# A change to a kernel

A Trainium2 kernel in raw Bass. Each change is traced through the code before it is run; then its result is given, and at the end why.

## The inputs

From the reference program:

~~~python
D_MODEL = 2048
BATCH = 1
SEQ = 512
DEPTH = 1
DEC_BATCH = 8
DEC_SEQ = 4
PAST_LEN = 2048
PAGE_SIZE = 128
N_HEADS = 8
N_KV_HEADS = 4
Q_PER_KV = N_HEADS // N_KV_HEADS
HEAD_DIM = 64
ROT_DIM = HEAD_DIM // 4
ROPE_THETA = 500000.0
Q_BLOCK = 128
ATT_WIDTH = N_HEADS * 2 * HEAD_DIM
KV_WIDTH = N_KV_HEADS * 2 * HEAD_DIM
LRU_WIDTH = 1024
LRU_BLOCKS = 8
LRU_BLOCK_W = LRU_WIDTH // LRU_BLOCKS
CONV_W = 4
LRU_C = 8.0
N_KEYS = 128
N_EXPERTS = N_KEYS * N_KEYS
PEER_HEADS = 8
PEER_TOPK = 16
PEER_KEY_DIM = 256
PEER_HALF = PEER_KEY_DIM // 2
PEER_POS_BLOCK = 128
RMS_EPS = 1e-6
OFF_Q = ATT_WIDTH
OFF_K = OFF_Q + KV_WIDTH
OFF_V = OFF_K + KV_WIDTH
OFF_L = OFF_V + LRU_WIDTH
OFF_GA = OFF_L + D_MODEL
IN_WIDTH = OFF_GA + D_MODEL
kernel_name = 'hybrid_diffattn_rglru_peer_step'
F32 = jnp.float32
~~~

The reference program's inputs, by name, type and shape:

~~~text
x_prompt: float32 [1, 512, 2048]
x_sample: float32 [8, 4, 2048]
cache_k: float32 [1, 160, 128, 4, 128]
cache_v: float32 [1, 160, 128, 4, 128]
state_conv: float32 [1, 8, 3, 1024]
state_h: float32 [1, 8, 1024]
page_table: int32 [8, 16]
norm1_g: float32 [1, 2048]
w_in: float32 [1, 2048, 7168]
lambda_q1: float32 [1, 64]
lambda_k1: float32 [1, 64]
lambda_q2: float32 [1, 64]
lambda_k2: float32 [1, 64]
subln_g: float32 [1, 128]
conv_w: float32 [1, 4, 1024]
conv_b: float32 [1, 1024]
lru_wa: float32 [1, 8, 128, 128]
lru_ba: float32 [1, 1024]
lru_wx: float32 [1, 8, 128, 128]
lru_bx: float32 [1, 1024]
lru_lambda: float32 [1, 1024]
w_att_up: float32 [1, 1024, 2048]
w_lru_up: float32 [1, 1024, 2048]
w_out: float32 [1, 2048, 2048]
norm2_g: float32 [1, 2048]
peer_wq: float32 [1, 2048, 2048]
peer_k1: float32 [1, 128, 128]
peer_k2: float32 [1, 128, 128]
peer_u: float32 [1, 16384, 2048]
peer_v: float32 [1, 16384, 2048]
final_g: float32 [2048]
~~~

## The kernel

This version passes the check below. Parts that the changes do not touch are left out, as marked.

~~~python
from contextlib import ExitStack, contextmanager
import numpy as np
import concourse.bass as bass
from concourse import mybir
F32 = mybir.dt.float32
I32 = mybir.dt.int32
U32 = mybir.dt.uint32
ALU = mybir.AluOpType
ACT = mybir.ActivationFunctionType
AX = mybir.AxisListType
P = 128
D = 2048
DC = D // P
SEQ, NB, NT = 512, 8, 4
TB = SEQ // P
NS = NB * NT
T = SEQ + NS
HALF = T // 2
NH, NG, HD = 8, 4, 64
AC = NH
LW, LB = 1024, 8
CW = 4
PAST, PAGE = 2048, 128
# ... lines 24 to 28 left out
HC = 256
COL_Q, COL_K, COL_V, COL_L, COL_GA, COL_GL = 0, 1024, 1536, 2048, 3072, 5120
NEG = -1e30
C_ID, C_CAUSAL, C_NEW, C_COMB, C_CS, C_ISC, C_REP, C_IOTA, C_ONE, C_PAGE, C_SEL, C_TOK = (
    0, 128, 256, 384, 448, 528, 530, 562, 578, 706, 707, 723)
C_END = 727
def shape_constants():
# ... lines 36 to 39 left out
    bb, g, comp, r, t = p // 64, p // 16 % 4, p // 8 % 2, p // 4 % 2, p % 4
# ... lines 41 to 60 left out
class Steps:
    def __init__(self, eng, sem):
        self.eng, self.sem, self.base, self.n = eng, sem, 0, 0
    def did(self, ins):
        ins.then_inc(self.sem, 1)
        self.n += 1
        return ins
    def settle(self):
        self.eng.wait_ge(self.sem, self.base + self.n)
# ... lines 70 to 77 left out
def build_trunk(nc, io):
    with ExitStack() as ctx:
# ... lines 80 to 83 left out
        PS = ctx.enter_context(nc.psum_tensor("PS", [P, 8, 512], F32))
        def at(off, words, spec=None, **dims):
            assert off + words <= AREA
            v = area[:, off:off + words]
            return v.rearrange(spec, **dims) if spec else v
        W_AT, X_AT, A_AT, L_AT, M_AT = 0, 16384, 25088, 29440, 33792
        R_AT = M_AT + 8704
        K_AT = AREA - 1500
        W = at(W_AT, 16384, "p (s k n) -> p s k n", s=4, k=DC)
        xnT = at(X_AT, DC * T, "p (k t) -> p k t", k=DC)
        attT = at(A_AT, AC * T, "p (h t) -> p h t", h=AC)
        lruT = at(L_AT, LB * T, "p (n t) -> p n t", n=LB)
        mT = at(M_AT, DC * T, "p (k t) -> p k t", k=DC)
        const = at(K_AT, C_END)
        ident, causal = const[:, C_ID:C_ID + P], const[:, C_CAUSAL:C_CAUSAL + P]
# ... lines 99 to 109 left out
        csel = small(1)
# ... lines 111 to 125 left out
        steps_v = Steps(nc.vector, sem("vector_steps"))
        steps_g = Steps(nc.gpsimd, sem("pool_steps"))
        held = {e.engine: sem(f"held_{n}") for n, e in enumerate((nc.vector, nc.scalar, nc.gpsimd, nc.tensor, nc.sync))}
        def settle_apart(steps):
            wait_apart(steps.eng, steps.sem, steps.base + steps.n)
        def wait_apart(eng, s, value):
            eng.wait_ge(s, value)
            eng.sem_inc(held[eng.engine], 1)
        out_done = sem("out_done")
        outs = [0]
        def store(eng, dst, src):
            eng.dma_start(dst, src).then_inc(out_done, 16)
# ... lines 138 to 148 left out
        def transposed_norm(k, src, dstT, gcol):
            nbank = 4 * 5
            def squares(act):
                if k == 0:
                    act.wait_ge(s_spl[3], 1)
                for tb in range(5):
# ... lines 155 to 158 left out
                    act.activation(junk[:rows(tb), tb % 2, :], src[:rows(tb), tb, :], ACT.Square,
                                   accum_out=ssq[:rows(tb), tb:tb + 1]).then_inc(s_sq, 1)
# ... lines 161 to 172 left out
            def scale(v):
                v.wait_ge(s_sq, 5 * (k + 1))
                v.tensor_scalar(rstd, ssq, 1.0 / D, EPS, ALU.mult, ALU.add).then_inc(s_ms, 1)
# ... lines 176 to 201 left out
            return squares, evac_scalar, scale, scale_block, evac_vector, turn
# ... lines 203 to 207 left out
        def load_gates(sp_, a, n):
            for m, name in enumerate(("lru_wa", "lru_wx")):
                sp_.dma_start(wab[:, a, m, :], io[name].rearrange("l n i j -> (l n) i j")[n]).then_inc(s_wab[a], 16)
        squares, evac_scalar, scale, scale_block, evac_vector, turn = transposed_norm(0, xs, xnT, 0)
        xp = io["x_prompt"][0].rearrange("(b p) d -> b p d", p=P)
        xsm = io["x_sample"].rearrange("b t d -> (b t) d")
        with nc.Block() as block:
            @block.sync
            def _(sp_):
                for tb in range(5):
                    sp_.dma_start(xs[:rows(tb), tb, :], xp[tb] if tb < TB else xsm).then_inc(s_x[tb], 16)
                    if tb == 0:
                        sp_.dma_start(const, io["const"]).then_inc(s_const, 16)
# ... lines 221 to 228 left out
            def _(act):
# ... lines 230 to 232 left out
                for r, name in enumerate(("conv_b", "lru_ba", "lru_bx", "lru_lambda")):
                    act.dma_start(prm[36 + r:37 + r, :], io[name]).then_inc(s_prm, 16)
                for r, name in enumerate(("lambda_q1", "lambda_k1", "lambda_q2", "lambda_k2")):
# ... lines 236 to 240 left out
                act.activation(lam2, stats[:, 0:2], ACT.Exp).then_inc(s_lame, 1)
                evac_scalar(act)
            @block.vector
            def _(v):
                v.memset(ssq, 1.0).then_inc(s_spl[3], 1)
                scale(v)
                v.wait_ge(s_lamq, 64)
                for a in range(2):
                    ins = v.tensor_tensor_reduce(lamp[:, a, :], lamq[:, 2 * a, :], lamq[:, 2 * a + 1, :], 1.0, 0.0,
                                                 ALU.mult, ALU.add, stats[:, a:a + 1])
# ... lines 251 to 261 left out
            def _(pe):
                pe.wait_ge(s_const, 16)
                pe.wait_ge(s_prm, 16 * 10)
                pe.transpose(PS[:, 7, 0:33], gains[0:33, :], ident[0:33, 0:33]).then_inc(s_gT, 1)
                for n in range(LB):
                    ins = pe.transpose(PS[:, 6, 40 * n:40 * n + 40], prm[0:40, n * P:(n + 1) * P], ident[0:40, 0:40])
# ... lines 268 to 271 left out
        vn = at(41472, 5 * 512, "p (b n) -> p b n", b=5)
        xlP = at(44032, LB * 515, "p (n t) -> p n t", n=LB)
        xlS = at(48152, LB * NB * 7, "p (n b j) -> p n b j", n=LB, b=NB)
# ... lines 275 to 281 left out
        hx = at(A_AT + 3248, NB)
# ... lines 283 to 287 left out
        def b_t(ap):
            return ap.rearrange("p (b t) -> p b t", b=NB)
        with nc.Block() as block:
            @block.sync
            def _(sp_):
# ... lines 293 to 298 left out
                with sp_.Fori(1, 4) as i:
                    for a in range(2):
# ... lines 301 to 303 left out
                        for m, name in enumerate(("lru_wa", "lru_wx")):
# ... lines 305 to 308 left out
            def _(pe):
# ... lines 310 to 324 left out
                with pe.Fori(0, 4) as i:
                    for a in range(2):
# ... lines 327 to 337 left out
                        for m in range(2):
                            pe.matmul(PS[:, 6 + m, :], wab[:, a, m, :], xc[:, a, 0:SEQ], start=True, stop=True)
                            ins = pe.matmul(PS[:, m, 0:NS], wab[:, a, m, :], xc[:, a, SEQ:T], start=True, stop=True)
                        ins.then_inc(s_gate, 1)
            @block.scalar
            def _(act):
                act.wait_ge(s_spl[0], 1)
                act.activation(sp[:, 1, :], sp[:, 0, :], ACT.Exp, scale=-1.0).then_inc(s_spl[1], 1)
                for n in range(LB):
# ... lines 347 to 349 left out
                    act.activation(xlP[:, n, 3 + HALF:515], PS[:, (2 * n + 1) % 4, 0:SEQ - HALF], ACT.Copy)
                    act.activation(xlS[:, n, :, 3:7], b_t(PS[:, (2 * n + 1) % 4, SEQ - HALF:HALF]),
                                   ACT.Copy).then_inc(s_xle, 1)
                def turn2(i, v_part):
                    for a in range(2):
                        for tb in range(5):
                            k = 5 * a + tb
                            wait_apart(act, s_qkv, i * 10 + k + 1)
                            if v_part:
                                dst = vn[:rows(tb), tb, HC * a:HC * (a + 1)]
                            else:
                                dst = qk[:rows(tb), tb, bass.ds(i * 512 + HC * a, HC)]
                            act.activation(dst, PS[:rows(tb), 4 + k % 2, 0:HC], ACT.Copy).then_inc(s_qkve, 1)
                        act.wait_ge(s_gate, i * 2 + a + 1)
                        for m, dst in ((0, rg), (1, ig)):
                            act.activation(dst[:, a, 0:SEQ], PS[:, 6 + m, :], ACT.Sigmoid, bias=pnb[:, a, 5 + m:6 + m])
                            ins = act.activation(dst[:, a, SEQ:T], PS[:, m, 0:NS], ACT.Sigmoid,
                                                 bias=pnb[:, a, 5 + m:6 + m])
                        ins.then_inc(s_sig, 1)
                        act.wait_ge(s_la, i * 2 + a + 1)
                        act.activation(av, rg[:, a, :], ACT.Exp)
                        act.activation(th, rg[:, a, :], ACT.Tanh, scale=-1.0).then_inc(s_ab, 1)
# ... lines 372 to 378 left out
            def _(v):
# ... lines 380 to 382 left out
                steps_v.did(v.tensor_scalar(neglam, neglam, -LAM_INIT, None, ALU.add))
                steps_v.settle()
                steps_v.did(v.scalar_tensor_tensor(csel, const[:, C_ISC + 1:C_ISC + 2], neglam,
                                                   const[:, C_ISC:C_ISC + 1], ALU.mult, ALU.add))
                v.wait_ge(s_pt, 16)
                steps_v.did(v.tensor_tensor(ptm.rearrange("p (b g) -> p b g", b=NB), pt.rearrange("p (b g) -> p b g", b=NB),
                                            const[:, C_SEL:C_SEL + 16].unsqueeze(1).broadcast_to([P, NB, 16]), ALU.mult))
                steps_v.settle()
                steps_v.did(v.tensor_reduce(ptf[:, 0, :], ptm.rearrange("p (b g) -> p b g", b=NB), AX.X, ALU.add))
                steps_v.settle()
                steps_v.did(v.tensor_scalar(ptf[:, 1, :], ptf[:, 0, :], 16.0, const[:, C_PAGE:C_PAGE + 1],
                                            ALU.mult, ALU.add))
                steps_v.settle()
                steps_v.did(v.tensor_scalar(ptf[:, 2, :], ptf[:, 1, :], 1.0, None, ALU.add))
                steps_v.settle()
                steps_v.did(v.tensor_copy(rowidx[:, 0:NB], ptf[:, 1, :]))
                steps_v.did(v.tensor_copy(rowidx[:, NB:2 * NB], ptf[:, 2, :]))
# ... lines 400 to 405 left out
                steps_v.did(v.tensor_scalar(sp[:, 2, :], sp[:, 1, :], 2.0, None, ALU.add))
                steps_v.settle()
                steps_v.did(v.reciprocal(sp[:, 2, :], sp[:, 2, :]))
# ... lines 409 to 413 left out
                steps_v.did(v.tensor_scalar(sp[:, 4, :], sp[:, 3, :], 1.0 / 17, 1.0 / 15, ALU.mult, ALU.add))
                for k in range(13, 0, -2):
# ... lines 416 to 418 left out
                    steps_v.did(v.tensor_scalar(sp[:, 4, :], sp[:, 4, :], 1.0 / k, None, ALU.add))
# ... lines 420 to 422 left out
                steps_v.did(v.tensor_tensor(sp[:, 6, :], sp[:, 5, :], sp[:, 7, :], ALU.add))
# ... lines 424 to 427 left out
                v.tensor_copy(xlS[:, :, :, 0:3], prmT[:, :, 0:24].rearrange("p n (b j) -> p n b j", b=NB)).then_inc(s_pad, 1)
                v.wait_ge(s_pad, 1)
                v.wait_ge(s_xle, 16)
                with steps_v.loop(4, 2 * 19) as i:
                    for a in range(2):
# ... lines 433 to 436 left out
                        xs_in = [xlP[:, bass.ds(n, 1), j:j + SEQ] for j in range(CW)]
                        xs_smp = [xlS[:, bass.ds(n, 1), :, j:j + NT].rearrange("p a b t -> p (a b) t") for j in range(CW)]
                        oP, oS = xc[:, a, 0:SEQ].unsqueeze(1), b_t(xc[:, a, SEQ:T])
                        steps_v.did(v.tensor_scalar(oP, xs_in[0], pnb[:, a, 0:1], pnb[:, a, 4:5], ALU.mult, ALU.add))
                        steps_v.did(v.tensor_scalar(oS, xs_smp[0], pnb[:, a, 0:1], pnb[:, a, 4:5], ALU.mult, ALU.add))
                        for j in range(1, CW):
                            steps_v.settle()
                            if j < CW - 1:
                                steps_v.did(v.scalar_tensor_tensor(oP, xs_in[j], pnb[:, a, j:j + 1], oP, ALU.mult, ALU.add))
                                steps_v.did(v.scalar_tensor_tensor(oS, xs_smp[j], pnb[:, a, j:j + 1], oS, ALU.mult, ALU.add))
                            else:
                                v.scalar_tensor_tensor(oP, xs_in[j], pnb[:, a, j:j + 1], oP, ALU.mult, ALU.add)
                                v.scalar_tensor_tensor(oS, xs_smp[j], pnb[:, a, j:j + 1], oS, ALU.mult,
                                                       ALU.add).then_inc(s_xc, 1)
# ... lines 451 to 456 left out
                        v.scalar_tensor_tensor(th, uu, 1.0, th, ALU.add, ALU.mult).then_inc(s_tm, 1)
# ... lines 458 to 460 left out
                        steps_v.did(v.tensor_tensor_scan(lruT[:, bass.ds(n, 1), 0:SEQ].rearrange("p a t -> p (a t)"),
                                                         av[:, 0:SEQ], uu[:, 0:SEQ], 0.0, ALU.mult, ALU.add))
                        hs = lruT[:, bass.ds(n, 1), SEQ:T].rearrange("p a (b t) -> p (a b) t", b=NB)
                        aS, uS = b_t(av[:, SEQ:T]), b_t(uu[:, SEQ:T])
                        prev = prmT[:, bass.ds(n, 1), 24:32].rearrange("p a b -> p (a b)").unsqueeze(2)
                        for t in range(NT):
                            steps_v.did(v.tensor_tensor(hx.unsqueeze(2), aS[:, :, t:t + 1], prev, ALU.mult))
                            steps_v.settle()
                            ins = v.tensor_tensor(hs[:, :, t:t + 1], hx.unsqueeze(2), uS[:, :, t:t + 1], ALU.add)
                            if t < NT - 1:
# ... lines 471 to 476 left out
        qT = at(0, NH * T, "p (h t) -> p h t", h=NH)
        kT = at(4352, NG * T, "p (g t) -> p g t", g=NG)
# ... lines 479 to 483 left out
        with nc.Block() as block:
            @block.vector
            def _(v):
                v.tensor_copy(last[:, :, 0:24].rearrange("p n (b j) -> p n b j", b=NB), xlS[:, :, :, 4:7])
                v.tensor_copy(last[:, :, 24:32], lruT[:, :, SEQ + NT - 1:T:NT])
                v.tensor_copy(last[:, :, 32:35], xlP[:, :, 512:515])
                v.tensor_copy(last[:, :, 35:36], lruT[:, :, SEQ - 1:SEQ]).then_inc(s_last, 1)
                for tb in range(5):
# ... lines 492 to 494 left out
                    cs = const[:np_, C_CS + 16 * tb:C_CS + 16 * tb + 8].unsqueeze(1).broadcast_to([np_, 24, 8])
                    sn = const[:np_, C_CS + 16 * tb + 8:C_CS + 16 * tb + 16].unsqueeze(1).broadcast_to([np_, 24, 8])
# ... lines 497 to 499 left out
                    for m, (x, y) in enumerate(((t1, cs), (t2, sn), (t2, cs), (t1, sn))):
# ... lines 501 to 503 left out
                    v.tensor_tensor(t2, tmp[:, 2], tmp[:, 3], ALU.add).then_inc(s_rope, 1)
# ... lines 505 to 507 left out
            def _(pe):
                pe.wait_ge(s_last, 1)
                for n in range(LB):
                    ins = pe.transpose(PS[0:36, 4 + n // 4, (n % 4) * P:(n % 4 + 1) * P], last[:, n, :], ident)
                ins.then_inc(s_lastT, 1)
                for tb in range(5):
                    pe.wait_ge(s_rope, tb + 1)
                    for q in range(3):
# ... lines 516 to 518 left out
                        for j in range(4):
                            ins = pe.transpose(PS[:, n % 4, j * P:j * P + rows(tb)],
                                               qk[:rows(tb), tb, (4 * q + j) * P:(4 * q + j + 1) * P], ident[:rows(tb), :rows(tb)])
                        ins.then_inc(s_qkt, 1)
            @block.scalar
            def _(act):
                for tb in range(5):
                    for q in range(3):
                        n = 3 * tb + q
                        dst = qT[:, 4 * q:4 * q + 4, tb * P:tb * P + rows(tb)] if q < 2 else kT[:, :, tb * P:tb * P + rows(tb)]
                        act.wait_ge(s_qkt, n + 1)
                        act.activation(dst, PS[:, n % 4, :].rearrange("p (j t) -> p j t", j=4)[:, :, 0:rows(tb)],
                                       ACT.Copy).then_inc(s_qke, 1)
            @block.sync
            def _(sp_):
# ... lines 534 to 537 left out
                for tb in range(5):
                    store(sp_, vp[tb] if tb < TB else vs, vn[:rows(tb), tb, :])
                for tb in range(5):
                    sp_.wait_ge(s_rope, tb + 1)
                    store(sp_, kp[tb] if tb < TB else ks, qk[:rows(tb), tb, 1024:1536])
                sp_.wait_ge(s_lrow, 1)
                store(sp_, io["conv_sample"][0].rearrange("b j c -> (b j) c"), lastrows[0:24, :])
                store(sp_, io["h_sample"][0], lastrows[24:32, :])
                store(sp_, io["conv_prompt"][0, 0], lastrows[32:35, :])
                store(sp_, io["h_prompt"][0], lastrows[35:36, :])
                sp_.wait_ge(out_done, 16 * outs[0])
        pb = at(8064, 2 * 2 * SEQ, "p (b c k) -> p b c k", b=2, c=2)
        wTb = at(10112, 2 * SEQ, "p (b k) -> p b k", b=2)
        dg = at(11136, 2 * 2 * P, "p (b c k) -> p b c k", b=2, c=2)
        st = at(11648, 3 * 8, "p (b c) -> p b c", b=3)
        qbd = at(39008, NB * NG * 64, "p (b g c) -> p b g c", b=NB, g=NG)
        kTn = at(44032, NG * NS, "p (g t) -> p g t", g=NG)
        s_qbd = sem("q_blockdiag")
        s_S, s_nb, s_p, s_dg = sem("scores"), sem("neg_max"), sem("exp"), sem("diagonals")
        s_wt, s_wte, s_pv, s_att = sem("weights_T"), sem("weights_T_sbuf"), sem("values"), sem("att_sbuf")
        s_mk = sem("masked")
        its = [(h, qb) for h in range(NH) for qb in range(TB)]
        SC = HD ** -0.5
        cache = [io[n].rearrange("l n (r k) g c -> (l n r) (k g c)", k=8) for n in ("cache_k", "cache_v")]
# ... lines 562 to 570 stand in the diff
        with nc.Block() as block:
            @block.gpsimd
            def _(g_):
                steps_g.did(g_.memset(qbd, 0.0))
                for c in range(2):
                    for g in range(NG):
                        for r in range(2):
                            col = 16 * g + 8 * c + 4 * r
                            steps_g.settle()
                            steps_g.did(g_.tensor_copy(qbd[64 * c:64 * c + 64, :, g, col:col + 4],
                                           qT[64 * c:64 * c + 64, 2 * g + r, SEQ:T].rearrange("p (b t) -> p b t", b=NB)))
# ... lines 582 to 588 stand in the diff
                    h, qb = its[it]
                    if it >= 3:
                        pe.wait_ge(s_p, it - 2)
                    for c in range(2):
                        ins = pe.matmul(PS[:, c + 2 * (it % 3), 0:(qb + 1) * P], qT[64 * c:64 * c + 64, h, qb * P:(qb + 1) * P],
                                        kT[64 * c:64 * c + 64, h // 2, 0:(qb + 1) * P], start=True, stop=True)
                    ins.then_inc(s_S, 1)
                def weights(it):
                    h, qb = its[it]
                    pe.wait_ge(s_dg, it + 1)
                    if it >= 1:
                        pe.wait_ge(s_wte, it)
                    for kb in range(qb + 1):
                        for c in range(2):
                            ins = pe.matmul(PS[:, 6, kb * P:(kb + 1) * P], pb[:, it % 2, c, kb * P:(kb + 1) * P],
                                            dg[:, it % 2, c, :], start=c == 0, stop=c == 1)
                    ins.then_inc(s_wt, 1)
                def values(it):
                    h, qb = its[it]
                    pe.wait_ge(s_wte, it + 1)
                    if it >= 1:
                        pe.wait_ge(s_att, it)
                    for kb in range(qb + 1):
                        ins = pe.matmul(PS[:, 7, 0:P], vn[:, kb, (h // 2) * P:(h // 2 + 1) * P],
                                        wTb[:, it % 2, kb * P:(kb + 1) * P], start=kb == 0, stop=kb == qb)
                    ins.then_inc(s_pv, 1)
                scores(0)
                scores(1)
                for it in range(len(its) + 1):
# ... lines 618 to 621 left out
                    if it >= 1:
                        values(it - 1)
            @block.vector
            def _(v):
                def front(it):
# ... lines 627 to 630 left out
                    steps_v.did(v.tensor_tensor(dgl, dgl, causal.unsqueeze(1).broadcast_to([P, 2, P]), ALU.add))
                    steps_v.settle()
                    steps_v.did(v.tensor_reduce(st[:, it % 3, 0:2], PS[:, b0:b0 + 2, 0:(qb + 1) * P], AX.X, ALU.max))
                    steps_v.settle()
                    v.tensor_scalar(st[:, it % 3, 2:4], st[:, it % 3, 0:2], -SC, None, ALU.mult).then_inc(s_nb, 1)
                def back(it):
# ... lines 637 to 639 left out
                    steps_v.did(v.reciprocal(st[:, it % 3, 6:8], st[:, it % 3, 4:6]))
# ... lines 641 to 643 left out
                    for c in range(2):
                        ins = v.tensor_scalar(dg[:, it % 2, c, :], ident, st[:, it % 3, 6 + c:7 + c], None, ALU.mult)
                    ins.then_inc(s_dg, 1)
                def take(it):
                    h, qb = its[it]
                    v.wait_ge(s_pv, it + 1)
                    v.tensor_copy(attT[:, h, qb * P:(qb + 1) * P], PS[:, 7, 0:P]).then_inc(s_att, 1)
# ... lines 651 to 660 left out
            def _(act):
                def exps(it):
                    h, qb = its[it]
                    act.wait_ge(s_nb, it + 1)
                    if it >= 2:
                        act.wait_ge(s_wt, it - 1)
                    for c in range(2):
                        ins = act.activation(pb[:, it % 2, c, 0:(qb + 1) * P], PS[:, c + 2 * (it % 3), 0:(qb + 1) * P],
                                             ACT.Exp, bias=st[:, it % 3, 2 + c:3 + c], scale=SC,
                                             accum_out=st[:, it % 3, 4 + c:5 + c])
                    ins.then_inc(s_p, 1)
                def take_weights(it):
                    h, qb = its[it]
                    act.wait_ge(s_wt, it + 1)
                    if it >= 2:
                        act.wait_ge(s_pv, it - 1)
                    act.activation(wTb[:, it % 2, 0:(qb + 1) * P], PS[:, 6, 0:(qb + 1) * P],
                                   ACT.Copy).then_inc(s_wte, 1)
                exps(0)
                for it in range(len(its)):
                    if it + 1 < len(its):
                        exps(it + 1)
# ... lines 683 to 691 stand in the diff
        s_new, s_nbs, s_ps, s_c64 = sem("new_scores"), sem("sample_neg_max"), sem("sample_exp"), sem("sample_diag")
# ... lines 693 to 833 stand in the diff
        w_q = io["peer_wq"][0].rearrange("(k p) n -> p k n", p=P)
        def load_up(sp_, cols):
            sp_.dma_start(W[:, 2, 0:AC, :], w_att_up[:, :, cols]).then_inc(w_in_sem[2], 16)
            sp_.dma_start(W[:, 2, AC:DC, :], w_lru_up[:, :, cols]).then_inc(w_in_sem[2], 16)
        def stage7_first_loads(sp_):
            load_w(sp_, 0, w_in[:, :, COL_GA:COL_GA + HC])
            load_w(sp_, 1, w_in[:, :, COL_GL:COL_GL + HC])
            load_up(sp_, slice(0, HC))
        SQW = AC * T // 2
        asq = at(33792, AC * T)
        ars = at(38144, AC * T)
        af = at(A_AT, AC * T)
        g08 = at(44300, 1)
        s_asq, s_ams, s_art, s_aps = sem("att_squares"), sem("att_mean_squares"), sem("att_root"), sem("att_sums")
        s_attn = sem("att_normed")
        sga = at(44400, 4 * HALF, "p (x t) -> p x t", x=4)
        sgl = at(45500, 4 * HALF, "p (x t) -> p x t", x=4)
# ... lines 851 to 854 left out
        with nc.Block() as block:
# ... lines 856 to 870 left out
            def _(pe):
# ... lines 872 to 879 left out
                with pe.Fori(0, NCH) as i:
# ... lines 881 to 890 left out
                    for x in range(4):
                        for part, src, free in ((0, attT, s_sga), (1, lruT, s_sgl)):
# ... lines 893 to 899 left out
            def _(act):
                for r in range(2):
                    sl = slice(SQW * r, SQW * (r + 1))
                    act.wait_ge(s_ams, r + 1)
                    act.activation(ars[:, sl], ars[:, sl], ACT.Sqrt).then_inc(s_art, 1)
                with act.Fori(0, NCH) as i:
                    for part, dst, tile_done, s, merged in ((0, sga, s_ga, s_sga, s_mA), (1, sgl, s_gl, s_sgl, s_mB)):
                        for x in range(4):
                            act.wait_ge(tile_done, i * 4 + x + 1)
                            act.wait_ge(merged, i * 4 + x + 1)
                            act.activation(dst[:, x, :], PS[:, 4 * part + x, 0:HALF], ACT.Sigmoid).then_inc(s, 1)
            @block.vector
            def _(v):
                v.sem_inc(s_mA, 4)
                v.sem_inc(s_mB, 4)
                for r in range(2):
                    sl = slice(SQW * r, SQW * (r + 1))
                    v.tensor_tensor(asq[:, sl], af[:, sl], af[:, sl], ALU.mult).then_inc(s_asq, 1)
                steps_v.did(v.tensor_scalar(g08, gT[:, 32:33], 1.0 - LAM_INIT, None, ALU.mult))
                for r in range(2):
                    v.wait_ge(s_aps, 8 * (r + 1))
                    v.tensor_scalar(ars[:, SQW * r:SQW * (r + 1)].rearrange("p (k t) -> p k t", k=8), PS[:, :, 0:HALF],
                                    1.0 / P, EPS, ALU.mult, ALU.add).then_inc(s_ams, 1)
                for r in range(2):
                    sl = slice(SQW * r, SQW * (r + 1))
                    v.wait_ge(s_art, r + 1)
                    steps_v.did(v.reciprocal(ars[:, sl], ars[:, sl]))
                    steps_v.settle()
                    v.scalar_tensor_tensor(af[:, sl], af[:, sl], g08, ars[:, sl], ALU.mult, ALU.mult).then_inc(s_attn, 1)
                with steps_v.loop(NCH, 4) as i:
                    for x in range(4):
                        dst = mT[:, bass.ds(i * 2 + x // 2, 1), (x % 2) * HALF:(x % 2 + 1) * HALF].rearrange("p a t -> p (a t)")
                        v.wait_ge(s_up, i * 4 + x + 1)
                        v.tensor_tensor(dst, sga[:, x, :], PS[:, x, 0:HALF], ALU.mult).then_inc(s_mA, 1)
                        steps_v.did(v.tensor_tensor(sgl[:, x, :], sgl[:, x, :], PS[:, 4 + x, 0:HALF], ALU.mult))
                        steps_v.settle()
                        v.tensor_tensor(dst, dst, sgl[:, x, :], ALU.add).then_inc(s_mB, 1)
# ... lines 937 to 944 left out
        with nc.Block() as block:
            @block.sync
            def _(sp_):
                for tb in range(5):
                    sp_.dma_start(h[:rows(tb), tb, :], xp[tb] if tb < TB else xsm).then_inc(s_xr, 16)
# ... lines 950 to 965 left out
            def _(v):
                v.sem_inc(s_hadd, 5)
                v.wait_ge(s_xr, 16 * 5)
                with v.Fori(0, NCH // 2) as i:
                    for a in range(2):
                        for tb in range(5):
                            v.wait_ge(s_o, i * 10 + 5 * a + tb + 1)
                            dst = h[:rows(tb), tb, bass.ds(i * (2 * HC) + HC * a, HC)]
                            v.tensor_tensor(dst, dst, PS[:rows(tb), tb, 0:HC], ALU.add).then_inc(s_hadd, 1)
# ... lines 975 to 979 left out
        squares, evac_scalar, scale, scale_block, evac_vector, turn = transposed_norm(1, h, xn2T, 16)
        with nc.Block() as block:
# ... lines 982 to 992 left out
            def _(v):
                scale(v)
# ... lines 995 to 1002 left out
            def _(pe):
                pe.wait_ge(s_kk, 32)
                for a in range(2):
                    ins = pe.transpose(PS[:, 4, a * NK:(a + 1) * NK], kk[:, a, :], ident)
# ... lines 1007 to 1036 left out
        def key_scores(tb, u=slice(0, 2)):
            return PS[:, 4 + tb // 2, (tb % 2) * 2 * NK:(tb % 2 + 1) * 2 * NK].rearrange("p (u n) -> p u n", u=2)[:, u]
        with nc.Block() as block:
# ... lines 1040 to 1062 left out
            def _(act):
                act.sem_inc(s_qpe, 4)
                with act.Fori(0, NCH // 2) as i:
                    for a in range(2):
# ... lines 1067 to 1071 left out
                        act.activation(gexp, rel, ACT.Exp).then_inc(s_gexp, 1)
            @block.vector
            def _(v):
# ... lines 1075 to 1081 left out
                with steps_v.loop(PH, per) as head:
# ... lines 1083 to 1097 left out
                    did(v.tensor_tensor(cand[:, :, 0:P].rearrange("p b (i j) -> p b i j", i=8),
                                        vals[:, :, 0, 0:8].unsqueeze(3).broadcast_to([P, 5, 8, 16]),
                                        vals[:, :, 1, :].unsqueeze(2).broadcast_to([P, 5, 8, 16]), ALU.add))
                    did(v.tensor_tensor(cand[:, :, P:SUMS], vals[:, :, 0, 8:16],
                                        vals[:, :, 1, 0:1].broadcast_to([P, 5, 8]), ALU.add))
# ... lines 1103 to 1127 left out
                    did(v.tensor_tensor(selpf[:, 0, :], selpf[:, 0, :], pick[:, 0, :], ALU.add))
                    did(v.tensor_tensor(selpf[:, 1, :], selpf[:, 1, :], pick[:, 0, :], ALU.subtract))
                    for u in range(2):
                        settle()
                        did(v.tensor_tensor(eq, selpf[:, u, :].unsqueeze(2).broadcast_to([P, 80, 16]),
                                            const[:, C_IOTA:C_IOTA + 16].unsqueeze(1).broadcast_to([P, 80, 16]), ALU.is_equal))
# ... lines 1134 to 1138 left out
                        did(v.tensor_reduce(pick[:, u, :], picked, AX.X, ALU.add))
                    settle()
                    pk = pick.rearrange("p u (b k) -> p u b k", b=5)
                    did(v.scalar_tensor_tensor(eid[:, 0:SEQ].rearrange("p (b m) -> p b m", b=TB)[:, :, bass.ds(head * 16, 16)],
                                               pk[:, 0, 0:TB], float(NK), pk[:, 1, 0:TB], ALU.mult, ALU.add))
                    did(v.scalar_tensor_tensor(eidS[0:NS, bass.ds(head * 16, 16)], pk[0:NS, 0, TB], float(NK),
                                               pk[0:NS, 1, TB], ALU.mult, ALU.add))
                    v.wait_ge(s_gexp, head + 1)
                    did(v.tensor_reduce(gsum, gexp, AX.X, ALU.add))
                    settle()
                    did(v.reciprocal(gsum, gsum))
                    settle()
                    did(v.tensor_tensor(gate[:, 0:SEQ].rearrange("p (b m) -> p b m", b=TB)[:, :, bass.ds(head * 16, 16)],
                                        gexp[:, 0:TB], gsum[:, 0:TB].unsqueeze(2).broadcast_to([P, TB, 16]), ALU.mult))
                    did(v.tensor_tensor(gateS[0:NS, bass.ds(head * 16, 16)], gexp[0:NS, TB],
                                        gsum[0:NS, TB:TB + 1].broadcast_to([NS, 16]), ALU.mult))
                    settle()
                for g in range(4):
                    for src, dst in ((eidS, eid), (gateS, gate)):
                        did(v.tensor_copy(dst[NS * g:NS * (g + 1), SEQ:T], src[0:NS, NS * g:NS * (g + 1)]))
                lo, hi, left, right = slice(0, HF), slice(HF, P), slice(P, P + HF), slice(P + HF, 2 * P)
# ... lines 1160 to 1177 left out
        SEG = [slice(0, P), slice(P, P + HF), slice(P + HF, 2 * P), slice(2 * P, 3 * P), slice(3 * P, SEQ), slice(SEQ, T)]
# ... lines 1179 to 1210 left out
        with nc.Block() as block:
# ... lines 1212 to 1238 left out
            def _(g_):
                g_.sem_inc(s_used, RING)
                def gather(table, turn_no, first):
                    for q in range(RING // 4):
                        wait_apart(g_, s_used, turn_no * RING + (4 * q + 4))
                        g_.tensor_copy(stage[:, 4 * q:4 * q + 4], eid[:, bass.ds(first + 4 * q, 4)]).then_inc(s_staged, 1)
                        wait_apart(g_, s_staged, turn_no * 2 + (q + 1))
# ... lines 1246 to 1249 left out
                def gather_products(j):
                    wait_apart(g_, s_elc, j + 1)
                    g_.tensor_copy(stage_e, eidx[:, bass.ds(j * PR, PR)]).then_inc(s_es, 1)
                    wait_apart(g_, s_es, j + 1)
# ... lines 1254 to 1261 left out
                g_.sem_inc(s_elc, 1)
                g_.wait_ge(s_eidx, 1)
                g_.wait_ge(s_all, 1)
# ... lines 1265 to 1270 left out
            def _(v):
# ... lines 1272 to 1286 left out
                def coefs(k):
                    cols = SEG[k]
# ... lines 1289 to 1304 left out
                def weigh(dst, first, trips, products_too):
                    with v.Fori(first, first + trips) as i:
                        for s in range(RING):
                            v.wait_ge(s_in[s], i * 16 + (16 * V0 + 16))
                            v.wait_ge(s_used, i * RING + (RING * V0 + s + RING))
                            v.scalar_tensor_tensor(dst, ring[s], acts[:, bass.ds(i * RING + s, 1)], dst, ALU.mult,
                                                   ALU.add).then_inc(s_used, 1)
# ... lines 1312 to 1362 left out
            def _(act):
# ... lines 1364 to 1378 left out
                def gelu(k):
                    cols = SEG[k]
                    act.wait_ge(s_act, k + 1)
                    act.activation(acts[:, cols], acts[:, cols], ACT.Gelu).then_inc(s_gelu, 1)
                def root(b):
# ... lines 1384 to 1392 left out
                    act.activation(junk2[0:np_], src, ACT.Square, accum_out=fsq[0:np_, b:b + 1]).then_inc(s_coef, 1)
                    act.wait_ge(s_coef, b + 1)
                    act.activation(frs[0:np_, b:b + 1], fsq[0:np_, b:b + 1], ACT.Sqrt, bias=eps[0:np_],
                                   scale=1.0 / D).then_inc(s_root2, 1)
# ... lines 1397 to 1425 left out
            def _(pe):
# ... lines 1427 to 1454 left out
                pe.wait_ge(s_vd, TB + 1)
# ... lines 1456 to 1480 left out
~~~

## The check

Each version is built for the chip and then run in the instruction-level simulator with its race detector on. The run must end, and the outputs must be finite and agree with the reference within bounds. A version can fail by a data race, a semaphore race, a deadlock, NaN or inf, wrong values, a read of memory that it has not written, or a refusal by the build. The simulator fills memory that was never written with NaN and refuses most reads of bytes that still belong to an earlier tile.

## Change 1, to the kernel above

~~~diff
--- before.py
+++ after.py
@@ -562,9 +562,14 @@
         slots = at(W_AT, 16384, "p (s m) -> p s m", s=4)
         kv = at(W_AT, 16384, "p (s j n) -> p s j n", s=4, j=8)
         s_cache = [sem(f"cache_slot{s}_in") for s in range(4)]
-        def slot_of(bb, hf):
-            return 3 - 2 * bb - hf
-        def load_cache(g_, what, b, hf, slot):
+        halves = [item for b in range(NB + 1) for item in
+                  [(0, b, hf) for hf in range(2) if b < NB] + [(1, b - 1, hf) for hf in range(2) if b]]
+        def slot_of(what, b, hf):
+            return 3 - halves.index((what, b, hf)) % 4
+        def wait_cache(eng, what, b, hf):
+            eng.wait_ge(s_cache[slot_of(what, b, hf)], 16 * (halves.index((what, b, hf)) // 4 + 1))
+        def load_cache(g_, what, b, hf):
+            slot = slot_of(what, b, hf)
             g_.indirect_dma_start(slots[:, slot, :], None, cache[what],
                                   bass.IndirectOffsetOnAxis(ap=rowidx[:, hf * NB + b:hf * NB + b + 1], axis=0)
                                   ).then_inc(s_cache[slot], 16)
@@ -582,7 +587,7 @@
                 steps_g.settle()
                 g_.tensor_copy(kTn, kT[:, :, SEQ:T]).then_inc(s_qbd, 1)
                 g_.wait_ge(s_qbd, 1)
-                load_cache(g_, 0, 0, 0, slot_of(0, 0))
+                load_cache(g_, 0, 0, 0)
             @block.tensor
             def _(pe):
                 def scores(it):
@@ -683,9 +688,9 @@
                     take_weights(it)
         KTs = at(33792, 4 * 512, "p (s k) -> p s k", s=4)
         pS = at(35840, PAST + NS)
-        wTs = at(37920, 17 * 64, "p (j c) -> p j c", j=17)
+        wTs = at(37920, 17 * NS, "p (j c) -> p j c", j=17)
         snew = at(44160, NS)
-        comb = at(44192, 64)
+        comb = at(44192, NS)
         sst = at(44256, 16)
         vo = at(44300, 512)
         s_T, s_evA, s_evB, s_sc = sem("k_transposed"), sem("kT_scalar"), sem("kT_vector"), sem("sample_scores")
@@ -693,141 +698,154 @@
         s_w, s_wA, s_wB, s_v, s_pve = (sem("sample_weights_T"), sem("weights_T_scalar"), sem("weights_T_vector"),
                                       sem("sample_values"), sem("sample_att_sbuf"))
         s_vo, s_vt = sem("sample_values_sbuf"), sem("sample_values_T")
-        PAIRS = NB // 2
+        def half_rows(b):
+            return slice(64 * (b % 2), 64 * (b % 2) + 64)
         with nc.Block() as block:
             @block.gpsimd
             def _(g_):
-                for pr in range(PAIRS):
-                    for what in range(2):
-                        for bb in range(2):
-                            for hf in range(2):
-                                b, slot = 2 * pr + bb, slot_of(bb, hf)
-                                if (pr, what, bb, hf) == (0, 0, 0, 0):
-                                    continue
-                                if what == 0 and pr >= 1:
-                                    g_.wait_ge(s_v, 4 * (pr - 1) + 2 * bb + hf + 1)
-                                if what == 1:
-                                    g_.wait_ge(s_T, 16 * b + 8 * (hf + 1))
-                                load_cache(g_, what, b, hf, slot)
+                for q, (what, b, hf) in enumerate(halves):
+                    if q == 0:
+                        continue
+                    if q >= 4:
+                        what_, b_, hf_ = halves[q - 4]
+                        if what_ == 0:
+                            g_.wait_ge(s_T, 16 * b_ + 8 * (hf_ + 1))
+                        else:
+                            g_.wait_ge(s_v, 2 * b_ + hf_ + 1)
+                    load_cache(g_, what, b, hf)
             @block.tensor
             def _(pe):
-                def turn_keys(pr, n):
-                    bb, u = n // 16, n % 16
+                def turn_keys(b, u):
                     qd, g = u // 4, u % 4
-                    U = 32 * pr + n
-                    slot = slot_of(bb, u // 8)
+                    U = 16 * b + u
                     if u % 8 == 0:
-                        pe.wait_ge(s_cache[slot], 16 * (2 * pr + 1))
-                    if n < 3 and pr:
-                        pe.wait_ge(s_wA, pr)
-                        pe.wait_ge(s_wB, 2 * pr)
-                    elif U >= 3:
-                        pe.wait_ge((s_evA, s_evB)[(U - 3) % 2], (U - 3) // 2 + 1)
+                        wait_cache(pe, 0, b, u // 8)
+                    if U >= 2:
+                        pe.wait_ge((s_evA, s_evB)[U % 2], (U - 2) // 2 + 1)
                     for j in range(4):
-                        ins = pe.transpose(PS[:, 5 + U % 3, j * P:(j + 1) * P],
-                                           kv[:, slot, (qd % 2) * 4 + j, g * P:(g + 1) * P], ident)
+                        ins = pe.transpose(PS[:, 5 + U % 2, j * P:(j + 1) * P],
+                                           kv[:, slot_of(0, b, u // 8), (qd % 2) * 4 + j, g * P:(g + 1) * P], ident)
                     ins.then_inc(s_T, 1)
-                def score(pr, n):
-                    bb, u = n // 16, n % 16
+                def score(b, u):
                     qd, g = u // 4, u % 4
-                    U = 32 * pr + n
+                    U = 16 * b + u
                     pe.wait_ge((s_evA, s_evB)[U % 2], U // 2 + 1)
-                    if n == 0 and pr:
-                        pe.wait_ge(s_ps, pr)
-                    pe.matmul(PS[64 * bb:64 * bb + 64, qd, :], qbd[:, 2 * pr + bb, g, :], KTs[:, U % 4, :],
+                    if u == 0 and b >= 2:
+                        pe.wait_ge(s_ps, b - 1)
+                    pe.matmul(PS[half_rows(b), qd, :], qbd[:, b, g, :], KTs[:, U % 4, :],
                               start=g == 0, stop=g == 3).then_inc(s_sc, 1)
-                for pr in range(PAIRS):
-                    for n in range(34):
-                        if n < 32:
-                            turn_keys(pr, n)
-                        if n >= 2:
-                            score(pr, n - 2)
-                    if pr:
-                        pe.wait_ge(s_pve, pr)
-                    for bb in range(2):
-                        for g in range(NG):
-                            ins = pe.matmul(PS[64 * bb:64 * bb + 64, 4, 0:NS], qbd[:, 2 * pr + bb, g, :], kTn[:, g, :],
-                                            start=g == 0, stop=g == 3)
+                def new_scores(b):
+                    for g in range(NG):
+                        ins = pe.matmul(PS[half_rows(b), 4, 0:NS], qbd[:, b, g, :], kTn[:, g, :],
+                                        start=g == 0, stop=g == 3)
                     ins.then_inc(s_new, 1)
-                    pe.wait_ge(s_c64, pr + 1)
-                    pe.wait_ge(s_evA, 16 * (pr + 1))
-                    pe.wait_ge(s_evB, 16 * (pr + 1))
+                def values(b):
+                    R, o = half_rows(b), 64 * (b % 2)
+                    pe.wait_ge(s_c64, b + 1)
                     for j in range(16):
-                        ins = pe.matmul(PS[:, 5 + j // 8, (j % 8) * 64:(j % 8 + 1) * 64], pS[:, j * P:(j + 1) * P], comb,
+                        ins = pe.matmul(PS[:, 7, j * NS:(j + 1) * NS], pS[R, j * P:(j + 1) * P], comb[R],
                                         start=True, stop=True)
-                        if j % 8 == 7:
-                            ins.then_inc(s_w, 1)
-                    pe.matmul(PS[0:NS, 7, 0:64], pS[:, PAST:PAST + NS], comb, start=True, stop=True).then_inc(s_w, 1)
-                    pe.wait_ge(s_wA, pr + 1)
-                    pe.wait_ge(s_wB, 2 * (pr + 1))
-                    for bb in range(2):
-                        dst = PS[32 * bb:32 * bb + 32, 4, :]
-                        cols = slice(32 * bb, 32 * bb + 32)
-                        for hf in range(2):
-                            pe.wait_ge(s_cache[slot_of(bb, hf)], 16 * (2 * pr + 2))
-                            if hf == 0:
-                                pe.matmul(dst, wTs[0:NS, 16, cols], vn[0:NS, TB, :], start=True, stop=False)
-                            for j in range(8):
-                                ins = pe.matmul(dst, wTs[:, 8 * hf + j, cols],
-                                                kv[:, slot_of(bb, hf), j, :], start=False, stop=hf == 1 and j == 7)
-                            ins.then_inc(s_v, 1)
-                    pe.wait_ge(s_vo, pr + 1)
+                    ins.then_inc(s_w, 1)
+                    pe.matmul(PS[0:NS, 4, P:P + NS], pS[R, PAST:PAST + NS], comb[R], start=True, stop=True).then_inc(s_w, 1)
+                    pe.wait_ge(s_wA, b + 1)
+                    pe.wait_ge(s_wB, b + 1)
+                    if b:
+                        pe.wait_ge(s_pve, b)
+                    dst = PS[o:o + NS, 4, :]
+                    pe.matmul(dst, wTs[0:NS, 16, :], vn[0:NS, TB, :], start=True, stop=False)
+                    for hf in range(2):
+                        wait_cache(pe, 1, b, hf)
+                        for j in range(8):
+                            ins = pe.matmul(dst, wTs[:, 8 * hf + j, :], kv[:, slot_of(1, b, hf), j, :],
+                                            start=False, stop=hf == 1 and j == 7)
+                        ins.then_inc(s_v, 1)
+                    pe.wait_ge(s_vo, b + 1)
                     for g in range(NG):
-                        for bb in range(2):
-                            o = 32 * bb + 8 * g
-                            ins = pe.matmul(PS[:, 4, o:o + 8], vo[0:64, g * P:(g + 1) * P], ident[0:64, o:o + 8],
-                                            start=True, stop=True)
+                        ins = pe.matmul(PS[:, 4, 64 + 8 * g:72 + 8 * g], vo[o:o + NS, g * P:(g + 1) * P],
+                                        ident[o:o + NS, o + 8 * g:o + 8 * g + 8], start=True, stop=True)
                     ins.then_inc(s_vt, 1)
-            def take_keys(eng, copy, pr, parity, s):
-                for n in range(parity, 32, 2):
-                    U = 32 * pr + n
+                for b in range(NB + 1):
+                    if b < NB:
+                        for n in range(18):
+                            if n < 16:
+                                turn_keys(b, n)
+                            if n >= 2:
+                                score(b, n - 2)
+                        new_scores(b)
+                    if b:
+                        values(b - 1)
+            def take_keys(eng, copy, b, parity, s):
+                for n in range(parity, 16, 2):
+                    U = 16 * b + n
                     eng.wait_ge(s_T, U + 1)
                     if U >= 4:
                         eng.wait_ge(s_sc, U - 3)
-                    copy(KTs[:, U % 4, :], PS[:, 5 + U % 3, :]).then_inc(s, 1)
+                    copy(KTs[:, U % 4, :], PS[:, 5 + U % 2, :]).then_inc(s, 1)
             @block.scalar
             def _(act):
                 def copy(dst, src):
                     return act.activation(dst, src, ACT.Copy)
-                for pr in range(PAIRS):
-                    take_keys(act, copy, pr, 0, s_evA)
-                    act.wait_ge(s_nbs, pr + 1)
-                    act.activation(pS[:, 0:PAST].rearrange("p (a k) -> p a k", a=4), PS[:, 0:4, :], ACT.Exp, bias=sst[:, 3:4],
-                                   scale=SC, accum_out=sst[:, 4:5])
-                    act.activation(pS[:, PAST:PAST + NS], snew, ACT.Exp, bias=sst[:, 3:4], scale=SC,
-                                   accum_out=sst[:, 5:6]).then_inc(s_ps, 1)
-                    act.wait_ge(s_w, 3 * pr + 1)
-                    copy(wTs[:, 0:8, :].rearrange("p j c -> p (j c)"), PS[:, 5, :]).then_inc(s_wA, 1)
+                def take_weights(b):
+                    act.wait_ge(s_w, 2 * b + 1)
+                    if b:
+                        act.wait_ge(s_v, 2 * b)
+                    copy(wTs[:, 0:16, :].rearrange("p j c -> p (j c)"), PS[:, 7, :]).then_inc(s_wA, 1)
+                def exps(b):
+                    R = half_rows(b)
+                    act.wait_ge(s_nbs, b + 1)
+                    act.activation(pS[R, 0:PAST].rearrange("p (a k) -> p a k", a=4), PS[R, 0:4, :], ACT.Exp,
+                                   bias=sst[R, 3:4], scale=SC, accum_out=sst[R, 4:5])
+                    act.activation(pS[R, PAST:PAST + NS], snew[R], ACT.Exp, bias=sst[R, 3:4], scale=SC,
+                                   accum_out=sst[R, 5:6]).then_inc(s_ps, 1)
+                for b in range(NB + 1):
+                    if b < NB:
+                        take_keys(act, copy, b, 0, s_evA)
+                    if b:
+                        take_weights(b - 1)
+                    if b < NB:
+                        exps(b)
             @block.vector
             def _(v):
-                for pr in range(PAIRS):
-                    take_keys(v, v.tensor_copy, pr, 1, s_evB)
-                    v.wait_ge(s_new, pr + 1)
-                    steps_v.did(v.tensor_tensor(snew, PS[:, 4, 0:NS], const[:, C_NEW + NS * pr:C_NEW + NS * (pr + 1)], ALU.add))
-                    steps_v.did(v.tensor_reduce(sst[:, 0:1], PS[:, 0:4, :], AX.XY, ALU.max))
-                    steps_v.settle()
-                    steps_v.did(v.tensor_reduce(sst[:, 1:2], snew, AX.X, ALU.max))
-                    steps_v.settle()
-                    steps_v.did(v.tensor_tensor(sst[:, 2:3], sst[:, 0:1], sst[:, 1:2], ALU.max))
-                    steps_v.settle()
-                    v.tensor_scalar(sst[:, 3:4], sst[:, 2:3], -SC, None, ALU.mult).then_inc(s_nbs, 1)
-                    v.wait_ge(s_ps, pr + 1)
-                    steps_v.did(v.tensor_tensor(sst[:, 6:7], sst[:, 4:5], sst[:, 5:6], ALU.add))
-                    steps_v.settle()
-                    steps_v.did(v.reciprocal(sst[:, 7:8], sst[:, 6:7]))
-                    steps_v.settle()
-                    v.tensor_scalar(comb, const[:, C_COMB:C_COMB + 64], sst[:, 7:8], csel, ALU.mult,
-                                    ALU.mult).then_inc(s_c64, 1)
-                    v.wait_ge(s_w, 3 * pr + 2)
-                    v.tensor_copy(wTs[:, 8:16, :].rearrange("p j c -> p (j c)"), PS[:, 6, :]).then_inc(s_wB, 1)
-                    v.wait_ge(s_w, 3 * pr + 3)
-                    v.tensor_copy(wTs[0:NS, 16, :], PS[0:NS, 7, 0:64]).then_inc(s_wB, 1)
-                    v.wait_ge(s_v, 4 * (pr + 1))
-                    v.tensor_copy(vo[0:64], PS[0:64, 4, :]).then_inc(s_vo, 1)
-                    v.wait_ge(s_vt, pr + 1)
-                    cols = slice(SEQ + 2 * NT * pr, SEQ + 2 * NT * (pr + 1))
-                    v.tensor_copy(attT[:, :, cols].rearrange("p h (b t) -> p h b t", b=2),
-                                  PS[:, 4, 0:64].rearrange("p (b h t) -> p h b t", b=2, h=NH)).then_inc(s_pve, 1)
+                def take_new_weights(b):
+                    v.wait_ge(s_w, 2 * b + 2)
+                    if b:
+                        v.wait_ge(s_v, 2 * b)
+                    v.tensor_copy(wTs[0:NS, 16, :], PS[0:NS, 4, P:P + NS]).then_inc(s_wB, 1)
+                def softmax(b):
+                    R, bb = half_rows(b), b % 2
+                    v.wait_ge(s_new, b + 1)
+                    new = C_NEW + NS * (b // 2)
+                    steps_v.did(v.tensor_tensor(snew[R], PS[R, 4, 0:NS], const[R, new:new + NS], ALU.add))
+                    steps_v.did(v.tensor_reduce(sst[R, 0:1], PS[R, 0:4, :], AX.XY, ALU.max))
+                    steps_v.settle()
+                    steps_v.did(v.tensor_reduce(sst[R, 1:2], snew[R], AX.X, ALU.max))
+                    steps_v.settle()
+                    steps_v.did(v.tensor_tensor(sst[R, 2:3], sst[R, 0:1], sst[R, 1:2], ALU.max))
+                    steps_v.settle()
+                    v.tensor_scalar(sst[R, 3:4], sst[R, 2:3], -SC, None, ALU.mult).then_inc(s_nbs, 1)
+                    v.wait_ge(s_ps, b + 1)
+                    steps_v.did(v.tensor_tensor(sst[R, 6:7], sst[R, 4:5], sst[R, 5:6], ALU.add))
+                    steps_v.settle()
+                    steps_v.did(v.reciprocal(sst[R, 7:8], sst[R, 6:7]))
+                    steps_v.settle()
+                    v.tensor_scalar(comb[R], const[R, C_COMB + NS * bb:C_COMB + NS * (bb + 1)], sst[R, 7:8], csel[R],
+                                    ALU.mult, ALU.mult).then_inc(s_c64, 1)
+                def take_values(b):
+                    o = 64 * (b % 2)
+                    v.wait_ge(s_v, 2 * (b + 1))
+                    v.tensor_copy(vo[o:o + NS], PS[o:o + NS, 4, :]).then_inc(s_vo, 1)
+                    v.wait_ge(s_vt, b + 1)
+                    v.tensor_copy(attT[:, :, SEQ + NT * b:SEQ + NT * (b + 1)],
+                                  PS[:, 4, 64:64 + NS].rearrange("p (h t) -> p h t", h=NH)).then_inc(s_pve, 1)
+                for b in range(NB + 1):
+                    if b < NB:
+                        take_keys(v, v.tensor_copy, b, 1, s_evB)
+                    if b:
+                        take_new_weights(b - 1)
+                    if b < NB:
+                        softmax(b)
+                    if b:
+                        take_values(b - 1)
         w_att_up = io["w_att_up"][0].rearrange("(k p) n -> p k n", p=P)
         w_lru_up = io["w_lru_up"][0].rearrange("(k p) n -> p k n", p=P)
         w_out = io["w_out"][0].rearrange("(k p) n -> p k n", p=P)
~~~

### Trace

1. The diff, hunk by hunk.
 - Cache hunk: a flat list `halves` replaces pairwise slots. `slot_of`, `wait_cache` and `load_cache` go by list position, over `s_cache[0..3]`.
 - First load: `load_cache(g_, 0, 0, 0)`.
 - Buffers: `wTs` goes from 17\*64 to 17\*32 words and `comb` from 64 to 32.
 - Sample block: one pass per sample on 64 partitions instead of pairs. Keys use PS banks 5 and 6, scores 0-3, and weights bank 7. Bank 4 holds new scores (0:32), output turns (64:96), new weights (128:160) and values (whole bank). Semaphores are re-counted, and `values(b - 1)` runs after `new_scores(b)`.

2. Slots. For b=0 the list gives (0,0,0),(0,0,1). For b=1 it gives (0,1,0),(0,1,1),(1,0,0),(1,0,1). The total is 32.
 - q=0..3 take slots 3,2,1,0. q=4 is (1,0,0) in slot 3 and waits `s_T` 8.
 - q=8 is (1,1,0) and waits `s_v` 1.
 - q=30 is (1,7,0) in slot 1 and waits for halves[26]=(0,7,0), `s_T` 120.
 - Each reload follows the last read of its slot. That read followed `wait_cache`, so one `s_cache` semaphore never has two DMAs in flight, which the Trainium skill's page "DMA: Bandwidth & Descriptors" warns about. `16 * (q // 4 + 1)` matches: 16, then 32, up to 128.

3. Key turns. U writes bank 5+U%2 after `(s_evA, s_evB)[U % 2]` reaches (U-2)//2+1. U=2 waits evA 1, U=17 waits evB 8, and U=127 waits evB 63. Each is the evacuation of U-2, the bank's previous user. `KTs[:, U % 4, :]` is rewritten after `s_sc` U-3, that is, after score U-4. Both hold across sample boundaries because U runs on.

4. Scores. Samples b and b-2 share rows. `s_ps` >= b-1 before u=0 covers `exps(b-2)`, which itself follows the reduce through `s_nbs`. Sample b+1 writes the other 64 rows, not those ACT reads for sample b. The skill's page "PSUM — Partial Sum Buffer" says different quadrants of one bank may be accessed together, and rows 0:64 and 64:128 share no quadrant.

5. SBUF reuse by halves. `pS[R]`, `comb[R]`, `snew[R]` and `sst[R]` of sample b were last used by b-2. PE finishes `values(b-2)` before `new_scores(b)`, and `softmax(b)` starts on `s_new` b+1. `wTs` is shared by all samples: both copies wait `s_v` 2b, so `values(b-1)` has read it. `vo` alternates rows 0:32 and 64:96, with `s_vt` in between.

6. Shapes. `pS[R, ...]` and `comb[R]` both start at 0 or 64 with K=64, giving [128,32]. Sixteen of them fill bank 7's 512 columns. `vo[o:o+NS]` and `ident[o:o+NS, o+8g:o+8g+8]` share the start o and pick row o+8g+i. The result "(h t)" is 8\*4=32 columns, matching 64:96. Every tile written is read under the same rows. The `C_COMB` constant's content is in left-out lines.

7. Could the engines wait in a ring? At trip b, DVE runs keys, `take_new_weights(b-1)`, `softmax(b)`, `take_values(b-1)`.
 - `take_new_weights(b-1)` needs `s_w` 2b. PE gives that after `s_c64` b, which DVE gave at trip b-1.
 - `softmax(b)` needs `s_ps` b+1 from ACT, whose `take_weights(b-1)` needs `s_w` 2b-1.
 - PE's `s_vo` b comes after `softmax(b)`, which waits for no later PE work.
 - Trip 8 has only `values(7)`. There is no ring.

8. Bank 4 within a middle trip, b=2. `new_scores(2)` writes rows 0:64. `values(1)` then writes new weights into `PS[0:NS, 4, P:P + NS]`, the same quadrant that `softmax(2)` reads. Can those meet? DVE stands at `v.wait_ge(s_w, 2 * b + 2)` in `take_new_weights(1)`, ahead of `softmax(2)`, so the matmul is over first. `dst` for sample 1 is rows 64:96 while `softmax(2)` reads 0:64. The turn into `PS[:, 4, 64:96]` waits `s_vo` 2, given after `softmax(2)`. That closes each meeting.

9. Bank 4 between trips. `take_values(0)` ends by reading `PS[:, 4, 64:64 + NS]` on all 128 partitions, giving `s_pve` 1. What holds PE's next bank 4 write back? `new_scores(2)` has no `s_pve` wait of its own. But `score(2, 15)` waits `s_evB` 24, the last of DVE's `take_keys(2)` copies, which come after `take_values(0)` on that FIFO queue. So trips with keys are closed by `s_evB`.

10. The last trip, b=8, runs neither `turn_keys` nor `new_scores`, so the order found in step 9 is absent. The sequence is:
 - PE trip 7 ends in `values(6)`: it waits `s_vo` 7, writes four turns into bank 4 and gives `s_vt` 7.
 - DVE then copies `PS[:, 4, 64:64 + NS]` to `attT` and gives `s_pve` 7.
 - PE goes straight to `values(7)`. Its first wait is `pe.wait_ge(s_c64, b + 1)`, 8, met by `softmax(7)`, which DVE ran before `take_values(6)`. `s_vo` 7 came later still, so the wait is already satisfied.
 - PE writes bank 7, whose reader was closed by `s_wA` 7, then `pe.matmul(PS[0:NS, 4, P:P + NS], ...)`.
 - `pe.wait_ge(s_pve, b)`, 7, stands below that matmul, ahead of `dst` only.

11. Does another line order that matmul after the DVE copy? Its operands are `pS[64:128, ...]` and `comb[64:128]`, ready by `s_ps` 8 and `s_c64` 8. ACT's trip 8 gives nothing PE awaits before it. No wait remains between `s_vt` 7 and it. The bytes differ, columns 64:96 against 128:160, but both lie in bank 4, quadrant 0. The skill's PSUM page says a TensorE write and a VectorE read of one bank and quadrant collide even at disjoint columns, and asks for guarding by bank and quadrant. Sixteen bank 7 matmuls stand between, which likely delays the write past the copy, but delay is not order.

12. Weighing. Slots, counts, halves and shapes hold, and every middle trip is ordered. One unordered pair remains: sample 7's new-weights matmul against DVE's read of bank 4 for sample 6. Values would probably come out right, so the failure depends on the race detector judging bank 4 by ordering rather than by bytes or time. The forecast is a PSUM bank conflict, with a pass as the main alternative.

Verdict before the run: it fails with a data race (chance of passing: 38 in 100).

### Result

The version failed with a data race.

~~~text
PsumBankConflict: PSUM bank conflict (core 0): PE WRITE(PS) and the earlier DVE READ(PS) both use PSUM bank 4, partitions 0-31, and nothing orders them: the earlier instruction is DVE instruction #722 and engine PE is only synchronized with DVE instructions through #721.
Prior Instruction I-5089 : DVE TensorCopy wait:S[sample_values_T]>=7 out=[dt.float32@area_set+25624:[[53100, 128], [544, 8], [1, 4]]] in=[dt.float32@PS_set+2112:[[4096, 128], [1, 32]]]  update:S[sample_att_sbuf]++1
Current Instruction I-4463 :  PE Matmult out=[dt.float32@PS_set+2176:[[4096, 32], [1, 32]]] in=[dt.float32@area_set+3442592:[[53100, 64], [1, 32]], dt.float32@area_set+3436288:[[53100, 64], [1, 32]]] start_tensor_calc=True stop_tensor_calc=True tile_size=(64, 32) tile_position=(64, 0)  update:S[sample_weights_T]++1
~~~

## Trying a fix

Step 10 found this fault. DVE's read at `PS_set+2112` is `take_values(6)`, column 64; PE's write at `PS_set+2176` is `values(7)`'s new-weights matmul, column 128. The `s_pve` wait must precede that matmul; there it still guards `dst`.

~~~diff
--- before.py
+++ after.py
@@ -747,9 +747,9 @@
                                         start=True, stop=True)
                     ins.then_inc(s_w, 1)
+                    if b:
+                        pe.wait_ge(s_pve, b)
                     pe.matmul(PS[0:NS, 4, P:P + NS], pS[R, PAST:PAST + NS], comb[R], start=True, stop=True).then_inc(s_w, 1)
                     pe.wait_ge(s_wA, b + 1)
                     pe.wait_ge(s_wB, b + 1)
-                    if b:
-                        pe.wait_ge(s_pve, b)
                     dst = PS[o:o + NS, 4, :]
                     pe.matmul(dst, wTs[0:NS, 16, :], vn[0:NS, TB, :], start=True, stop=False)
~~~

`s_pve` 7 follows DVE's last bank 4 read for sample 6, so the matmul comes after it. The new risk is a ring: DVE gives `s_pve` b in `take_values(b - 1)`, which needs only `s_vt` b from the preceding `values(b - 1)`, before DVE asks for `s_w` 2b+2. No ring forms. What remains of trip 8 already waits on `s_wB` and `s_vo`; wrong values hidden until now are the main doubt. Chance of passing: 90 in 100.

The patched version passed the check.

The run confirms the ordering: the check found no race, deadlock or wrong value; the patched version was not run on a chip. The patch cures the fault and gives up only trip 8's overlap of that matmul with DVE's copy, since `s_evB` already ordered the earlier trips. The forecast's "needs only `s_vt` b" is false: `take_values(b - 1)` also awaits `s_v` 2b and stands behind `softmax(b)`. Its no-ring conclusion holds.

## Why change 1 failed

The deciding rule is bank × quadrant, not bytes. It is in the message and on the Trainium skill's PSUM page, which reports the collision on silicon when accesses overlap. Before the change, each pair's `s_pve` wait came ahead of its next new scores in bank 4, and new weights went to bank 7. Whether sixteen matmuls always outlast the copy was not run, so chip harm is possible but unsettled.

The trace in hindsight. The forecast of a failure by a PSUM bank conflict was right. Steps 9, 10 and 11 decided it and hold. The result settles step 12's doubt: the check judges bank 4 by ordering, not by bytes or time. Step 6 left the `C_COMB` constant open, in left-out lines; it does not bear on this failure, and the patched version's values passed. Step 11's "likely delays" is a guess about time that no run shows.

To carry over. When a loop is software-pipelined with an extra last trip, recheck on that trip every bank × quadrant order that came only from waits in the work it skips. A wait placed below a write does not protect that write.
